# A change to a kernel

A Trainium2 kernel in raw Bass. Each change is traced through the code before it is run; then its result is given, and at the end why.

## The inputs

From the reference program:

~~~python
D_MODEL = 1024
BATCH = 1
SEQ = 1024
DEPTH = 1
N_META = 16
DN_HEAD_DIM = 128
DN_HEADS = D_MODEL // DN_HEAD_DIM
DN_KEY_DIM = DN_HEADS * DN_HEAD_DIM
DN_VAL_DIM = DN_HEADS * DN_HEAD_DIM
QKV_DIM = 2 * DN_KEY_DIM + DN_VAL_DIM
DN_CONV = 4
CHUNK = 64
LEAD_PAD = (-N_META) % CHUNK
POOL_GROUPS = 4
POOL_WINDOWS = (2, 4, 8, 16)
POOL_GROUP_DIM = D_MODEL // 8
POOL_WIDTH = POOL_GROUPS * POOL_GROUP_DIM
POOL_OUT_GROUP = D_MODEL // POOL_GROUPS
N_BRANCHES = 2
SPLIT_SIZES = (QKV_DIM, DN_VAL_DIM, DN_HEADS, DN_HEADS, POOL_WIDTH, N_BRANCHES * D_MODEL)
IN_DIM = QKV_DIM + DN_VAL_DIM + 2 * DN_HEADS + POOL_WIDTH + N_BRANCHES * D_MODEL
D_FF = 256 * ((8 * D_MODEL // 3 + 255) // 256)
FFN_CONV = 3
NORM_EPS = 1e-6
kernel_name = 'hybrid_gdn_pool_meta_block'
_drawn_inputs = setup_inputs
def setup_inputs(seed: int = 0) -> dict:
    key = jax.random.key(seed)
    ks = jax.random.split(key, 16)
    f32 = jnp.float32
    def normal(k, shape, scale):
        return jax.random.normal(k, shape, f32) * scale
    x = normal(ks[0], (BATCH, SEQ, D_MODEL), 1.0)
    meta_tokens = normal(ks[1], (N_META, D_MODEL), 1.0)
    norm_mix = 1.0 + normal(ks[2], (DEPTH, D_MODEL), 0.02)
    w_in = normal(ks[3], (DEPTH, D_MODEL, IN_DIM), D_MODEL ** -0.5)
    conv_qkv = normal(ks[4], (DEPTH, DN_CONV, QKV_DIM), DN_CONV ** -0.5)
    a_log = jnp.log(jax.random.uniform(ks[5], (DEPTH, DN_HEADS), f32, 1.0, 16.0))
    dt = jnp.exp(jax.random.uniform(ks[6], (DEPTH, DN_HEADS), f32, math.log(1e-3), math.log(1e-1)))
    dt_bias = dt + jnp.log(-jnp.expm1(-dt))
    head_norm = 1.0 + normal(ks[7], (DEPTH, DN_HEAD_DIM), 0.02)
    w_pool = normal(ks[8], (DEPTH, POOL_GROUPS, POOL_GROUP_DIM, POOL_OUT_GROUP), POOL_GROUP_DIM ** -0.5)
    pool_scale = 1.0 + normal(ks[9], (DEPTH, D_MODEL), 0.02)
    w_out = normal(ks[10], (DEPTH, D_MODEL, D_MODEL), D_MODEL ** -0.5)
    norm_ffn = 1.0 + normal(ks[11], (DEPTH, D_MODEL), 0.02)
    w_up = normal(ks[12], (DEPTH, D_MODEL, 2 * D_FF), D_MODEL ** -0.5)
    conv_ffn = normal(ks[13], (DEPTH, FFN_CONV, 2 * D_FF), FFN_CONV ** -0.5)
    w_down = normal(ks[14], (DEPTH, D_FF, D_MODEL), D_FF ** -0.5)
    norm_final = 1.0 + normal(ks[15], (D_MODEL,), 0.02)
    return {'x': x, 'meta_tokens': meta_tokens, 'norm_mix': norm_mix, 'w_in': w_in,
            'conv_qkv': conv_qkv, 'a_log': a_log, 'dt_bias': dt_bias, 'head_norm': head_norm,
            'w_pool': w_pool, 'pool_scale': pool_scale, 'w_out': w_out, 'norm_ffn': norm_ffn,
            'w_up': w_up, 'conv_ffn': conv_ffn, 'w_down': w_down, 'norm_final': norm_final}
def setup_inputs(seed=0):
    import zlib
    import numpy as np
    out = dict(_drawn_inputs(seed))
    spreads = {}
    factors = {'norm_mix': 3.842,
     'head_norm': 27.535,
     'pool_scale': 22.164,
     'norm_ffn': 15.14,
     'norm_final': 8.173}
    for name, (base, spread) in spreads.items():
        noise = np.random.default_rng([zlib.crc32(name.encode()), seed]).standard_normal(out[name].shape)
        drawn = base * np.exp(spread * noise) if base else spread * noise
        out[name] = __import__('jax').numpy.asarray(drawn.astype(out[name].dtype))
    for name, factor in factors.items():
        out[name] = (out[name] * factor).astype(out[name].dtype)
    return out
~~~

## The kernel

This version passes the check below. Parts that the changes do not touch are left out, as marked.

~~~python
from contextlib import ExitStack
import numpy as np
import concourse.bass as bass
from concourse import mybir
F32 = mybir.dt.float32
F32R = mybir.dt.float32r
ACT = mybir.ActivationFunctionType
ALU = mybir.AluOpType
AX_X = mybir.AxisListType.X
P = 128
D = 1024
SEQ = 1024
META = 16
KT = D // P
T = META + SEQ
HEADS = 8
CH = 128
# ... lines 18 to 20 left out
HALO = 2
# ... lines 22 to 54 left out
SLOTS = 3
# ... lines 56 to 77 left out
STEPS = ["P1", "TKN", "V", "TKB", "GROW", "KK", "TQ", "TKG", "O", "SU", "QK", "TQD", "OT"]
DOUBLING = []
# ... lines 80 to 82 left out
LAST_Y = DOUBLING[-1]
TOP_X = DOUBLING[-2]
HALF = CH // 2
SQ = CH // 4
assert LEVELS == [SQ // 2, SQ, HALF] and SQ == 32
PREP_STEPS = [s for s in STEPS if s not in REC and s not in DOUBLING]
FORM = {"TKN": ("kn", 0), "TKB": ("kb", 1), "TQ": ("qn", 0), "TKG": ("kg", 1), "TQD": ("qd", 0)}
PIECES = [(0, 3), (3, 6), (6, 8)]
FEATURE_HALVES = slice(0, KT // 2), slice(KT // 2, KT)
FILLS = {"P1": 2, "TKN": 0, "V": 1, "TKB": 0, "GROW": 1, "KK": 2, "TQ": 2, "TKG": 2, "O": 2, "SU": 2, "QK": 1,
         "TQD": 2, "OT": 3, "X0": 1, "Y0": 2, "X1": 1, "Y1": 1, "X2": 1, "Y2": 1}
assert sum(FILLS.values()) == 9 * len(PIECES) and FILLS["P1"] < len(PIECES)
FIRST_PLAN = ["TKN", ("pool", 0), "TKB", ("pool", 1), "GROW", ("pool", 2), ("pool", 3), "KK", ("pool", 4), "TQ",
# ... lines 96 to 114 left out
def pieces_after(name):
    first = sum(FILLS[s] for s in STEPS[:STEPS.index(name)])
    return range(first, first + FILLS[name])
def units_after(name):
    return [p // len(PIECES) for p in pieces_after(name) if p % len(PIECES) == len(PIECES) - 1]
def hybrid_block(nc, x, meta_tokens, norm_mix, w_in, conv_qkv, a_log, dt_bias, head_norm, w_pool,
                 pool_scale, w_out, norm_ffn, w_up, conv_ffn, w_down, norm_final, consts, out):
    with ExitStack() as ctx:
        def sem(name):
            return ctx.enter_context(nc.semaphore(name))
# ... lines 125 to 127 left out
        def at(name, shape, dt, offset=None):
# ... lines 129 to 174 left out
        names = ["knt", "qnt", "kbt", "nmx", "ex", "at_m"]
        live = ["qdt", "kgt", "kd", "vb", "qkm", "rr", "vv", "st", "ots"]
        (tk, form, knt, qnt, kbt, nmx, ex, at_m, bds, rrs, tth, blk, sol, upd, zs, gs, yl, qdt, kgt, kd, vb, qkm, rr,
         vv, st, ots) = plan(
            [("tk", [P, QKV_TILES, P], F32), ("form", [P, 2, HEADS, P], F32)]
            + [(n, [P, HEADS, P], F32) for n in names]
            + [("bds", [P, HEADS, SQ], F32), ("rrs", [P, HEADS, SQ], F32), ("tth", [HALF, HEADS, HALF], F32)]
# ... lines 182 to 186 left out
        xms = nmx[:, :, HALF:HALF + SQ]
        tts = nmx[:, :, HALF + SQ:P]
# ... lines 189 to 205 left out
        db = ctx.enter_context(nc.psum_tensor("db", [P, 4, 512], F32))
# ... lines 207 to 215 left out
        def square(p):
            return slice(SQ * p, SQ * (p + 1))
# ... lines 218 to 223 left out
        def first(n):
            return isinstance(n, int) and n == 0
        s_const = sem("s_const")
        s_zero = sem("s_zero")
# ... lines 228 to 272 left out
        s_ps = {n: sem(f"s_ps_{n}") for n in STEPS}
        s_ev = {n: sem(f"s_ev_{n}") for n in STEPS}
# ... lines 275 to 289 left out
        s_yg = sem("s_yg")
# ... lines 291 to 325 left out
        def heads(m, h):
            return m[:, h * HEADS // 2:(h + 1) * HEADS // 2, :]
        def dbank(name, h):
            return db[:, 2 * (STEPS.index(name) % 2) + h, :].rearrange("p (m c) -> p m c", m=HEADS // 2)
        def side(m):
            return slice(m % 2 * HALF, m % 2 * HALF + HALF)
        def tbank(b, n):
            return db[:, b, :].rearrange("p (k c) -> p k c", k=4)[:, :, 0:n]
        block = ctx.enter_context(nc.Block())
        @block.sync
        def _(sp):
            def load_w(n, src, i=0, per=3, wide=False):
                if n >= SLOTS:
                    sp.wait_ge(s_wlo, n - SLOTS + 1 + per * i)
                dst = w_raw[:, n % SLOTS, :]
                if not wide:
                    dst = dst.rearrange("p (k c) -> p k c", k=KT)
                sp.dma_start(dst, src).then_inc(s_w[n % SLOTS], 16)
            def cols(w, c0):
                return w[0, :, bass.ds(c0, P)].rearrange("(k p) c -> p k c", p=P)
# ... lines 346 to 377 left out
            def invert(c):
                sp.wait_ge(s_ev["KK"], 2 * c + 2)
                for p in range(P // SQ):
                    sp.dma_start(by_rows(blk_d)[square(p)], at_m[square(p), :, square(p)]).then_inc(s_bst, 16)
# ... lines 382 to 389 left out
            for j, c0 in enumerate((Z_COL, GA_COL, GB_COL)):
                load_w(W_ZG + j, cols(w_in, c0))
# ... lines 392 to 394 left out
            sp.wait_ge(s_zero, 4)
# ... lines 396 to 405 left out
            with sp.Fori(0, HEADS - 1) as i:
                for j, c0 in enumerate((Z_COL, GA_COL, GB_COL)):
                    load_w(W_ZG + 3 + j, cols(w_in, c0 + P + P * i), i)
# ... lines 409 to 417 left out
            def load_y(b, src, dst):
                o, w = OBLOCKS[b]
                sp.dma_start(dst[b % 2][:, :, :], src[:, o:o + w].rearrange("(k p) t -> p k t", p=P)
                             ).then_inc((s_ygin if dst is yg else s_yin)[b % 2], 16)
# ... lines 422 to 426 left out
            sp.wait_ge(s_ev["QK"], 2 * NCH)
            sp.wait_ge(s_ps["TQD"], 2 * NCH)
# ... lines 429 to 431 left out
            sp.wait_ge(s_ps[LAST_Y], 2 * (NCH - 1))
# ... lines 433 to 435 left out
            sp.wait_ge(s_ps["O"], 2 * NCH)
# ... lines 437 to 475 left out
        def _(pool):
            pool.memset(tiny[:, :], 0.0)
            pool.drain()
            pool.memset(eps_t, EPS).then_inc(s_zero, 1)
            pool.memset(prow[:, :, :], 0.0)
            pool.memset(ab_beta[:, :], 0.0)
            pool.memset(ab_g[:, :], 0.0).then_inc(s_zero, 1)
            pool.wait_ge(s_zero, 2)
# ... lines 484 to 486 left out
            def rows(v):
                return v.rearrange("o (i p) -> (o i) p", p=P)
            cf = conv_ffn.rearrange("o j (i p) -> (o j i) p", p=P)
            for dst, src in ((prow[0:R_PSC, 0, :], conv_qkv.rearrange("o j (i p) -> (o j i) p", p=P)),
                             (prow[R_PSC:R_PSC + 8, 0, :], rows(pool_scale)),
                             (prow[R_HN:R_HN + 1, 0, :], head_norm),
                             (prow[0:88, 1, :], cf[0:88, :]), (prow[0:44, 2, :], cf[88:132, :])):
                pool.dma_start(dst, src).then_inc(s_prow, 16)
            def w_low(n, i=0, per=3):
                pool.wait_ge(s_whi, n + 1 + per * i)
                pool.tensor_tensor(w_lo[:, n % SLOTS, :], w_raw[:, n % SLOTS, :],
                                   w_hi[:, n % SLOTS, :].bitcast(F32), ALU.subtract).then_inc(s_wlo, 1)
            pool.memset(xb[:, :, 0:3], 0.0)
            pool.memset(sl[:, 0:PAD], 0.0)
            pool.memset(px[:, 0:16], 0.0)
            pool.memset(pa[:, 0:16], 0.0)
            pool.memset(pb[:, 0:16], 0.0).then_inc(s_zero, 1)
            w_low(W_AB)
            w_low(W_QKV)
            w_low(W_QKV + 1)
            for j in range(2, 5):
                w_low(W_QKV + j)
            with pool.Fori(0, QKV_TILES // 3 - 1) as i:
                for j in range(5, 8):
                    w_low(W_QKV + j, i)
            for n in range(W_QKV + QKV_TILES + 2, W_ZG):
                w_low(n)
            def mask(c):
                pool.tensor_tensor(nmx[:, :, :], per_head(factor(GCUM, c)),
                                   over_heads(cst[:, C_NEG:C_NEG + P]), ALU.add).then_inc(s_nm, 1)
            def state_parts(c):
                pool.tensor_tensor(kd[:, :, :], tk[:, HEADS:2 * HEADS, :], per_head(factor(FKD, c)),
                                   ALU.mult).then_inc(s_kd, 1)
                pool.tensor_tensor(vb[:, :, :], tk[:, 2 * HEADS:, :], per_head(factor(FV, c)),
                                   ALU.mult).then_inc(s_vb, 1)
            def substitute(c):
                n = BLKS * HEADS
                low = blk[0:n, :].rearrange("p (r c) -> p r c", c=SUB)
                inv = sol[0:n, :].rearrange("p (r c) -> p r c", c=SUB)
                pool.memset(sol[0:n, :], 0.0)
                pool.drain()
                pool.memset(sol[0:n, ::SUB + 1], 1.0)
                pool.drain()
                pool.wait_ge(s_blk, 32 * c + 32)
                for j in range(SUB - 1):
                    rest = SUB - 1 - j
                    out = upd[0:n, 0:rest * (j + 1)].rearrange("p (r c) -> p r c", c=j + 1)
                    pool.tensor_tensor(out, low[:, j, j + 1:].unsqueeze(2).broadcast_to([n, rest, j + 1]),
                                       inv[:, j, 0:j + 1].unsqueeze(1).broadcast_to([n, rest, j + 1]), ALU.mult)
                    pool.drain()
                    t = pool.tensor_tensor(inv[:, j + 1:, 0:j + 1], inv[:, j + 1:, 0:j + 1], out, ALU.subtract)
                    if j < SUB - 2:
                        pool.drain()
                t.then_inc(s_sol, 1)
            pool.wait_ge(s_plo, 4)
            mask(0)
            pool.memset(tth[:, :, :], 0.0)
            pool.memset(bds[:, :, :], 0.0).then_inc(s_zero, 1)
            w_low(W_ZG)
            w_low(W_ZG + 1)
            substitute(0)
            w_low(W_ZG + 2)
            pool.wait_ge(s_gfree, U_ZG)
            pool.wait_ge(s_yb[0], 16 * 4)
# ... lines 551 to 556 stand in the diff
                pool.memset(heads(st, h), 0.0).then_inc(s_ev["SU"], 1)
            with pool.Fori(0, HEADS) as i:
                pool.wait_ge(s_ev[LAST_Y], 2 * i + 2)
                mask(i + 1)
                substitute(i + 1)
                pool.wait_ge(s_ps["SU"], 2 * i + 2)
                pool.wait_ge(s_ps["OT"], 2 * i + 2)
                pool.wait_ge(s_tk, 16 * i + 32)
                state_parts(i + 1)
                for j in range(3):
                    w_low(W_ZG + 3 + j, i)
            for n in range(3, KT):
                w_low(W_OUT + n)
            for j in range(4):
                w_low(W_UP0 + j)
            with pool.Fori(0, FFN_ITERS - 1) as i:
                for j in range(6):
                    w_low(W_FFN + j, i, 6)
            w_low(W_LAST)
            w_low(W_LAST + 1)
        @block.tensor
        def _(pe):
            def w_ready(n, i=0, per=3):
                pe.wait_ge(s_wlo, n + 1 + per * i)
            def unit(n, bank, o, w, k0=0, k1=KT):
                for k in range(k0, k1):
                    w1, w2 = (v[:, n % SLOTS, k * P:(k + 1) * P] for v in (w_hi, w_lo))
                    u1, u2 = (v[:, k, o:o + w] for v in (u_hi, u_lo))
                    for m, (wt, u) in enumerate(((w1, u1), (w1, u2), (w2, u1))):
                        mm = pe.matmul(gb[:, bank, 0:w], wt, u, start=(k == 0 and m == 0),
                                       stop=(k == KT - 1 and m == 2))
                return mm
            def turn_tokens(j):
                pe.wait_ge(s_xs, j + 1)
                n = META if j == 0 else P
                for h in range(2):
                    if j >= 2:
                        pe.wait_ge(s_u, 2 * (j - 2) + h + 1)
                    for k in range(4 * h, 4 * h + 4):
                        t = pe.transpose(db[:, 2 * (j % 2) + h, k % 4 * P:k % 4 * P + n],
                                         xs[0:n, j % 2, k * P:(k + 1) * P], cst[0:n, C_ID:C_ID + n])
                    t.then_inc(s_nt, 1)
            pe.wait_ge(s_const, 16)
            for j in range(FIRST_TOKENS[0] + 1):
                turn_tokens(j)
            later = list(range(FIRST_TOKENS[0] + 1, KT + 1))
            for b, (o, w) in enumerate(BLOCKS):
                for n in range(3):
                    q = 3 * b + n
                    w_ready(W_AB + n)
                    if q >= 3:
                        pe.wait_ge(s_gfree, q - 2)
                    for hf in range(2):
                        if later:
                            turn_tokens(later.pop(0))
# ... lines 612 to 626 left out
            def turn(n, first=False):
                pe.wait_ge(s_sl, n + 1)
                if not first:
                    pe.wait_ge(s_tm, n)
                for r, (c0, c1) in enumerate(((0, 4), (4, 8), (8, NCH))):
                    for c in range(c0, c1):
                        t = pe.transpose(db[:, r, (c - c0) * P:(c - c0 + 1) * P], sl[:, c * P:(c + 1) * P], ident)
# ... lines 634 to 638 left out
            with pe.Fori(0, QKV_TILES // 3 - 1) as i:
                for j in range(3, 6):
                    project(W_QKV + j, U_QKV + 3 * j, i)
                    turn(3 * i + j - 1)
            for g in range(4):
                project(W_POOL + g, U_POOL + 3 * g)
                if g == 0:
                    turn(QKV_TILES - 1)
                    pe.wait_ge(s_const, 32)
                    pe.wait_ge(s_ab, 1)
                    pe.wait_ge(s_prm, 3)
                    for c in range(NCH):
                        for m, src in enumerate((ab_beta, ab_g)):
                            t = pe.transpose(mb[:, (m * NCH + c) * 16:(m * NCH + c + 1) * 16],
                                             src[:, c * P:(c + 1) * P], cst[0:16, C_ID:C_ID + 16])
                    t.then_inc(s_abT, 1)
                elif g == 1:
                    pe.wait_ge(s_gtok, 1)
                    pe.matmul(mb[:, 288:288 + NCH * HEADS], cst[:, C_CUM:C_CUM + P], gtok[:, :], start=True, stop=True)
                    pe.matmul(mb[:, 360:360 + NCH * HEADS], cst[:, C_CUM + P - 1:C_CUM + P].broadcast_to([P, P]),
                              gtok[:, :], start=True, stop=True).then_inc(s_gcum, 1)
            def project_pool(q):
                g, j = GROUPS[q // 2], q
                w_ready(W_WPOOL)
                pe.wait_ge(s_plo, q // 2 + 1)
                ws = slice(g * 2 * P + (j % 2) * P, g * 2 * P + (j % 2 + 1) * P)
                w1, w2 = (v[:, W_WPOOL % SLOTS, ws] for v in (w_hi, w_lo))
                for b, (o, w) in enumerate(OBLOCKS):
                    pe.wait_ge(s_gfree, U_WPOOL - 3 + 3 * j + b + 1)
                    u1, u2 = (v[:, g, OFF + o:OFF + o + w] for v in (p_hi, p_lo))
                    for m, (wt, u) in enumerate(((w1, u1), (w1, u2), (w2, u1))):
                        mm = pe.matmul(gb[:, b, 0:w], wt, u, start=(m == 0), stop=(m == 2))
                    mm.then_inc(s_g, 1)
            def settled():
                pe.wait_ge(s_const, 32)
            def step(name, c, freed):
                bank = 2 * (STEPS.index(name) % 2)
                def each(inputs, op, tiles=False):
                    for h in range(2):
                        if tiles:
                            settled()
                        if freed:
                            pe.wait_ge(s_ev[freed[0]], freed[1] + h + 1)
                        for s, v in inputs:
                            pe.wait_ge(s, v + h + 1)
                        for m in range(4):
                            t = op(db[:, bank + h, m * P:(m + 1) * P], 4 * h + m)
                        t.then_inc(s_ps[name], 1)
                def squares(inputs, op):
                    for h in range(2):
                        settled()
                        if freed:
                            pe.wait_ge(s_ev[freed[0]], freed[1] + h + 1)
                        for s, v in inputs:
                            pe.wait_ge(s, v + h + 1)
# ... lines 694 to 699 stand in the diff
                    return lambda o, m: pe.matmul(o, a[:, m, :], b[:, m, :], start=True, stop=True)
                done = {n: (s_ev[n], 2 * (c - 1) if n in DOUBLING and n != LAST_Y else 2 * c) for n in STEPS}
                if name in FORM:
                    f, n = FORM[name]
                    pe.wait_ge(s_form[f], c + 1)
                    each([], turned(form[:, n]))
                elif name == "GROW":
# ... lines 707 to 715 stand in the diff
                    def lower(o, m):
                        for p in range(P // SQ):
                            t = pe.matmul(o[square(p), :], at_m[square(p), m, square(p)], bds[square(p), m, :],
                                          start=True, stop=True)
                        return t
                    squares([done["KK"]], lower)
                elif name == "Y0":
                    def upper(o, m):
                        for p in range(P // SQ):
                            t = pe.matmul(o[square(p), :], xms[square(p), m, :], rrs[square(p), m, :],
                                          start=True, stop=True)
                        return t
                    squares([done["X0"]], upper)
                elif name == "X1":
                    settled()
                    pe.wait_ge(s_tt, c)
                    def left_squares(o, m):
                        for p in (0, 2):
                            t = pe.matmul(o[square(p + 1), :], at_m[square(p), m, square(p + 1)], tts[square(p), m, :],
                                          start=True, stop=True)
                        return t
                    squares([], left_squares)
                elif name == "Y1":
                    def right_squares(o, m):
                        for p in (0, 2):
                            pe.matmul(o[square(p), :], xms[square(p + 1), m, :], rrs[square(p + 1), m, :],
                                      start=True, stop=True)
                        return pe.matmul(o[square(1), :], rrs[square(1), m, :], xms[square(1), m, :],
                                         start=True, stop=True)
                    squares([done["X1"], done["Y0"]], right_squares)
                elif name == TOP_X:
                    settled()
                    pe.wait_ge(s_rd, c + 1)
                    each([done["Y1"]], lambda o, m: pe.matmul(
                        o[side(m), 0:HALF], at_m[0:HALF, m, HALF:], tth[:, m, :], start=True, stop=True), True)
                elif name == LAST_Y:
                    each([done[TOP_X]], lambda o, m: pe.matmul(
                        o[side(m), 0:HALF], nmx[HALF:, m, 0:HALF], rr[HALF:, m, HALF:], start=True, stop=True), True)
                elif name == "P1":
                    pe.wait_ge(s_ev["SU"], 2 * c + 2)
                    each([done["TKG"]], product(kgt, st))
                elif name == "V":
                    pe.wait_ge(s_rd, c + 1)
                    each([done["P1"], done[LAST_Y]], product(rr, orx))
                elif name == "O":
                    def both(o, m):
                        pe.matmul(o, qdt[:, m, :], st[:, m, :], start=True, stop=False)
                        return pe.matmul(o, qkm[:, m, :], vv[:, m, :], start=False, stop=True)
                    each([done["V"], done["QK"], done["TQD"]], both)
                elif name == "SU":
                    pe.wait_ge(s_kd, c + 1)
                    each([done["V"]], product(kd, vv))
                elif name == "OT":
                    pe.wait_ge(s_on, c + 1)
                    each([], turned(orx))
# ... lines 771 to 779 left out
            pe.wait_ge(s_ev["QK"], 2)
            pe.wait_ge(s_ev["TQD"], 2)
# ... lines 782 to 795 left out
            with pe.Fori(0, HEADS) as i:
                for k, name in enumerate(STEPS):
                    held = same_banks(name, STEPS[:k])
                    c = i if name in REC else i + 1
                    if not held:
                        freed = (LAST_Y, 2 * i)
                    elif held[-1] in REC:
                        freed = (held[-1], 2 * i + 2 if held[-1] == "SU" else 2 * i)
                    else:
                        freed = (held[-1], 2 * i if held[-1] in DOUBLING else 2 * i + 2)
                    step(name, c, freed)
# ... lines 807 to 810 left out
            def back(j):
                n, c0 = (HALO, 0) if j == 0 else (P, HALO + (j - 1) * P)
                for h in range(2):
                    if j >= 1:
                        pe.wait_ge(s_h2, 2 * (j - 1) + h + 1)
                    for k in range(4):
                        t = pe.transpose(db[0:n, h, k * P:(k + 1) * P], ht[:, 4 * h + k, c0:c0 + n], ident)
                    t.then_inc(s_h2T, 1)
            def forth(j):
                n = HALO if j == 0 else P
                pe.wait_ge(s_hx, j + 1)
                for h in range(2):
                    if j >= 1:
                        pe.wait_ge(s_u2, 2 * (j - 1) + h + 1)
                    for k in range(4 * h, 4 * h + 4):
                        t = pe.transpose(db[:, 2 + h, k % 4 * P:k % 4 * P + n], hx[0:n, j % 2, k * P:(k + 1) * P],
# ... lines 827 to 829 left out
            for kind, *tile in OUT_PLAN:
# ... lines 831 to 849 left out
                elif kind == "back":
                    if tile[0] == 0:
                        pe.wait_ge(s_ev["OT"], 2 * NCH)
                        pe.wait_ge(s_ev["O"], 2 * NCH)
# ... lines 854 to 862 left out
            def down_part(n, u, q):
# ... lines 864 to 866 left out
                for m, (a, wt) in enumerate(((a1, w1), (a1, w2), (a2, w1))):
                    mm = pe.matmul(db[:, u % 4, :], a, wt, start=(q == 0 and m == 0), stop=(q == 1 and m == 2))
# ... lines 869 to 898 left out
        def _(act):
# ... lines 900 to 902 left out
            def root(j, n, src, junk, done):
                act.activation(junk, src, ACT.Square, accum_out=nss[0:n, j:j + 1])
                act.drain()
                act.activation(nss[0:n, j:j + 1], nss[0:n, j:j + 1], ACT.Sqrt, bias=eps_t[0:n, :],
                               scale=1.0 / D).then_inc(done, 1)
# ... lines 908 to 923 left out
            act.wait_ge(s_zero, 1)
            act.activation(tiny[:, 56:57], eps_t, ACT.Sqrt)
            norm_root(0)
            for j in range(KT + 1):
                if j < KT:
                    norm_root(j + 1)
                n, c0 = (META, 0) if j == 0 else (P, META + (j - 1) * P)
                for h in range(2):
                    act.wait_ge(s_nt, 2 * j + h + 1)
                    act.activation(u_hi[:, 4 * h:4 * h + 4, c0:c0 + n], tbank(2 * (j % 2) + h, n),
# ... lines 934 to 936 left out
                elif j == 6:
                    act.wait_ge(s_hd, 32)
                    act.wait_ge(s_zero, 3)
# ... lines 940 to 963 left out
            def silu(n):
                act.wait_ge(s_conv, n + 1)
                if not first(n):
                    act.wait_ge(s_tmps, 3 * n)
                act.activation(sl[:, PAD:], cacc[:, :], ACT.Silu).then_inc(s_sl, 1)
            def by_tokens(n, squared):
                if not first(n):
                    act.wait_ge(s_spill, 16 * n)
                if squared and not first(n):
                    act.wait_ge(s_ssq, n)
                for r, (c0, c1) in enumerate(((0, 4), (4, 8), (8, NCH))):
                    act.wait_ge(s_tmps, 3 * n + r + 1)
                    if squared:
                        q = act.activation(sq[:, c0:c1, :].rearrange("p c d -> p (c d)"), db[:, r, 0:(c1 - c0) * P],
                                           ACT.Square)
                    t = act.activation(tm[:, c0:c1, :].rearrange("p c d -> p (c d)"), db[:, r, 0:(c1 - c0) * P],
# ... lines 980 to 1055 left out
            def copy_halves(name, dst, c):
                for h in range(2):
                    act.wait_ge(s_ps[name], 2 * c + h + 1)
                    act.activation(heads(dst, h), dbank(name, h), ACT.Copy).then_inc(s_ev[name], 1)
            def act_step(name, c):
                if name == "TQ":
                    copy_halves(name, qnt, c)
                elif name == "TKN":
                    copy_halves(name, knt, c)
# ... lines 1065 to 1068 left out
                elif name == "GROW":
                    for h in range(2):
                        act.wait_ge(s_ev[name], 2 * c + h + 1)
                        act.activation(heads(ex, h), heads(ex, h), ACT.Exp).then_inc(s_dec, 1)
                elif name == "Y0":
                    act.wait_ge(s_ps["V"], 2 * c)
# ... lines 1075 to 1082 left out
                elif name == "O":
                    for h in range(2):
                        act.wait_ge(s_ps[name], 2 * c + h + 1)
                        act.activation(heads(ots, h), dbank(name, h), ACT.Square).then_inc(s_osq, 1)
                        act.activation(heads(orx, h), dbank(name, h), ACT.Copy).then_inc(s_ev[name], 1)
# ... lines 1088 to 1090 left out
                elif name == "OT":
                    copy_halves(name, ots, c)
                    act.wait_ge(s_ev[name], 2 * c + 2)
# ... lines 1094 to 1129 left out
            def y_high(b):
                o, w = OBLOCKS[b]
                for hf in range(2):
                    ks = slice(4 * hf, 4 * hf + 4)
                    act.wait_ge(s_y1, 2 * b + hf + 1)
                    act.activation(u_hi[:, ks, o:o + w], yo[b % 2][:, ks, :], ACT.Copy).then_inc(s_yhi, 1)
            def high2(j):
                n, c0 = (HALO, 0) if j == 0 else (P, HALO + (j - 1) * P)
                for h in range(2):
                    act.wait_ge(s_hnt, 2 * j + h + 1)
                    act.activation(u_hi[:, 4 * h:4 * h + 4, c0:c0 + n], tbank(2 + h, n), ACT.Copy).then_inc(s_u2hi, 1)
# ... lines 1141 to 1168 left out
            def take(j, before, i=0):
                dst = xg if j % 2 == 0 else xv
                for b, (o, w) in enumerate(OBLOCKS):
                    act.wait_ge(s_g, before + b + 1 + 12 * i)
                    act.activation(dst[:, o:o + w], gb[:, b, 0:w], ACT.Copy).then_inc(s_gfree, 1)
            def gate(p):
                act.wait_ge(s_cg, p + 1)
                if not first(p):
# ... lines 1177 to 1217 left out
            for hf in range(2):
                cols = slice(hf * SEQ // 2, (hf + 1) * SEQ // 2)
# ... lines 1220 to 1225 left out
        def _(dve):
            def drain():
                dve.drain()
            def scale(j):
# ... lines 1230 to 1233 left out
                dve.scalar_tensor_tensor(xs[0:n, j % 2, :], xt[0:n, j % 3, :], nss[0:n, j:j + 1], gmix[0:n, :],
                                         ALU.mult, ALU.mult).then_inc(s_xs, 1)
            dve.wait_ge(s_gmix, 32)
            scale(0)
            for j in range(KT + 1):
                if j < KT:
                    scale(j + 1)
                n, c0 = (META, 0) if j == 0 else (P, META + (j - 1) * P)
                for h in range(2):
                    dve.wait_ge(s_uhi, 2 * j + h + 1)
                    dst = slice(4 * h, 4 * h + 4), slice(c0, c0 + n)
                    dve.tensor_tensor(u_lo[:, dst[0], dst[1]], tbank(2 * (j % 2) + h, n),
                                      u_hi[:, dst[0], dst[1]].bitcast(F32), ALU.subtract).then_inc(s_u, 1)
            dve.wait_ge(s_prm, 3)
            taps = 4
            def conv(n, slot, taken=None):
                dve.wait_ge(s_gfree, U_QKV + 3 * n + 3 if taken is None else taken)
                if not first(n):
# ... lines 1252 to 1254 left out
                dve.tensor_scalar(cacc[:, :], xb[:, slot, 3:3 + T], tap(taps - 1), None, ALU.mult)
                for j in range(taps - 2, -1, -1):
                    drain()
                    t = dve.scalar_tensor_tensor(cacc[:, :], xb[:, slot, j:j + T], tap(j), cacc[:, :],
                                                 ALU.mult, ALU.add)
# ... lines 1260 to 1264 left out
            dve.wait_ge(s_zero, 3)
# ... lines 1266 to 1278 left out
            dve.tensor_scalar(ab_g[:, PAD:], ab_g[:, PAD:], hdp[:, 2:3], -1.0, ALU.mult, ALU.mult).then_inc(s_ab, 1)
# ... lines 1280 to 1286 left out
                dve.wait_ge(s_gcum, 1)
                dve.tensor_copy(gflat(GCUM), mb[:, 288:288 + NCH * HEADS])
                drain()
                dve.tensor_tensor(gtmp[:, 0, :], mb[:, 360:360 + NCH * HEADS], gflat(GCUM), ALU.subtract).then_inc(s_gsb, 1)
            def factors():
                dve.wait_ge(s_exp, 1)
                dve.reciprocal(ssq[:, 0:2 * HEADS, :], ssq[:, 0:2 * HEADS, :])
                drain()
                rq = ssq[:, 0:HEADS, :].rearrange("p h c -> p c h")
                rk = ssq[:, HEADS:2 * HEADS, :].rearrange("p h c -> p c h")
                eg = gtmp[:, 1, :].rearrange("p (c h) -> p c h", h=HEADS)
                el = gtmp[:, 2, :].rearrange("p (c h) -> p c h", h=HEADS)
                dve.tensor_scalar(fac[:, FQ], rq, float(P) ** -0.5, None, ALU.mult)
                dve.tensor_copy(fac[:, FK], rk)
                dve.tensor_tensor(fac[:, FKD], rk, el, ALU.mult)
                dve.tensor_tensor(fac[:, FKB], rk, fac[:, FV], ALU.mult)
                drain()
                dve.tensor_tensor(fac[:, FQD], fac[:, FQ], eg, ALU.mult)
                dve.tensor_tensor(fac[:, FKG], fac[:, FKB], eg, ALU.mult).then_inc(s_fac, 1)
                drain()
            def scaled(f, n, src, kind, c):
                dve.tensor_tensor(form[:, n], tk[:, src * HEADS:(src + 1) * HEADS, :], per_head(factor(kind, c)),
                                  ALU.mult).then_inc(s_form[f], 1)
            def forms_first(c):
                dve.tensor_copy(gcur, factor(GCUM, c)).then_inc(s_gcp, 1)
                dve.wait_ge(s_tk, 16 * c + 16)
                scaled("kn", 0, 1, FK, c)
                scaled("kb", 1, 1, FKB, c)
            for q, g in enumerate(GROUPS):
                if q:
                    dve.wait_ge(s_phi, q)
                dve.wait_ge(s_gfree, U_POOL + 3 * q + 3)
                src = px
                for k in range(g + 1):
                    dst = (pa, pb)[k % 2]
                    dve.tensor_tensor(dst[:, 16:], src[:, 16:], src[:, 16 - 2 ** k:16 + T - 2 ** k], ALU.add)
                    drain()
                    src = dst
                dst = pool_out(g)
                dve.tensor_scalar(dst[:, 16:], src[:, 16:], 1.0 / WINDOWS[g], None, ALU.mult)
                drain()
                dve.tensor_tensor(dst[:, 16:32], dst[:, 16:32], cst[:, C_INV + 16 * g:C_INV + 16 * g + 16], ALU.mult)
                drain()
                dve.tensor_tensor(dst[:, 16:], dst[:, 16:], px[:, 16:], ALU.subtract).then_inc(s_pw, 1)
                dve.wait_ge(s_phi, q + 1)
                dve.tensor_tensor(p_lo[:, g, :], dst[:, 16:], p_hi[:, g, :].bitcast(F32),
                                  ALU.subtract).then_inc(s_plo, 1)
                drain()
                if q == 0:
                    cumulate()
                elif q == 1:
                    factors()
                elif q == 2:
                    forms_first(0)
            def halves(name, turns, op, out_sem):
# ... lines 1342 to 1347 stand in the diff
                if name == "TKN":
                    dve.wait_ge(s_ps[name], 2 * c + 2)
                elif name == "TKB":
                    halves(name, c, lambda h: dve.tensor_copy(heads(kbt, h), dbank(name, h)), s_ev[name])
                elif name == "GROW":
                    dve.wait_ge(s_nm, c + 1)
                    halves(name, c, lambda h: dve.tensor_tensor(heads(ex, h), dbank(name, h), heads(nmx, h),
                                                                ALU.subtract), s_ev[name])
                elif name == "KK":
# ... lines 1357 to 1371 stand in the diff
                    dve.transpose(rrs[:, :, :], bds[:, :, :]).then_inc(s_rr, 1)
                elif name == "X0":
                    dve.wait_ge(s_ps[name], 2 * c)
                    dve.tensor_tensor(xms, dsquares(name), cst[:, C_LV:C_LV + SQ].unsqueeze(1).broadcast_to(
                        [P, HEADS, SQ]), ALU.mult).then_inc(s_ev[name], 2)
                elif name == "Y0":
                    dve.wait_ge(s_ps[name], 2 * c)
                    dve.tensor_tensor(rrs[:, :, :], rrs[:, :, :], dsquares(name), ALU.subtract).then_inc(s_ev[name], 2)
                    drain()
                    dve.transpose(tts, rrs[:, :, :]).then_inc(s_tt, 1)
                elif name == "X1":
                    dve.wait_ge(s_ps[name], 2 * c)
                    for p in (1, 3):
                        t = dve.tensor_copy(xms[square(p), :, :], dsquares(name)[square(p), :, :])
                    t.then_inc(s_ev[name], 2)
                elif name == "Y1":
                    dve.wait_ge(s_rd, c + 1)
                    dve.wait_ge(s_ps[name], 2 * c)
                    dve.tensor_scalar(tth[square(1), :, square(0)], dsquares(name)[square(1), :, :], -1.0, None, ALU.mult)
                    for p in (0, 2):
                        t = dve.tensor_scalar(rr[square(p), :, square(p + 1)], dsquares(name)[square(p), :, :], -1.0, None,
                                              ALU.mult)
                    t.then_inc(s_ev[name], 2)
                elif name == TOP_X:
                    for h in range(2):
                        dve.wait_ge(s_ps[name], 2 * (c - 1) + h + 1)
                        for m in range(2):
                            t = dve.tensor_copy(heads(nmx, h)[HALF:, m::2, 0:HALF],
                                                dbank(name, h)[side(m), m::2, 0:HALF])
                        t.then_inc(s_ev[name], 1)
                elif name == LAST_Y:
                    for h in range(2):
                        dve.wait_ge(s_ps[name], 2 * (c - 1) + h + 1)
                        for m in range(2):
                            t = dve.tensor_scalar(heads(rr, h)[0:HALF, m::2, HALF:],
                                                  dbank(name, h)[side(m), m::2, 0:HALF], -1.0, None, ALU.mult)
                        t.then_inc(s_ev[name], 1)
                elif name == "P1":
                    dve.wait_ge(s_vb, c + 1)
                    halves(name, c, lambda h: dve.tensor_tensor(heads(orx, h), heads(vb, h), dbank(name, h),
                                                                ALU.subtract), s_ev[name])
                elif name == "O":
                    dve.wait_ge(s_ps[name], 2 * c + 2)
                    dve.tensor_tensor(st[:, :, :], st[:, :, :], per_head(factor(EGT, c)), ALU.mult)
                    dve.wait_ge(s_osq, 2 * c + 2)
                    dve.tensor_reduce(oss, ots[:, :, :], AX_X, ALU.add).then_inc(s_oss, 1)
                elif name == "SU":
                    drain()
                    halves(name, c, lambda h: dve.tensor_tensor(heads(st, h), heads(st, h), dbank(name, h),
                                                                ALU.add), s_ev[name])
                elif name == "TQD":
                    output_scale(c - 1)
            def output_scale(c):
                dve.wait_ge(s_ort, c + 1)
                dve.reciprocal(orr, orr)
                drain()
                dve.wait_ge(s_ev["O"], 2 * c + 2)
                dve.tensor_tensor(orx[:, :, :], orx[:, :, :], per_head(orr), ALU.mult).then_inc(s_on, 1)
# ... lines 1430 to 1433 left out
            dve.wait_ge(s_zero, 5)
            for p in range(P // SQ):
                t = dve.transpose(rr[square(p), :, square(p)], bds[square(p), :, :])
            t.then_inc(s_ev[LAST_Y], 2)
            dve.drain().then_inc(s_rd, 1)
            def gated(u, i):
                t, b = divmod(u, 3)
                o, w = OBLOCKS[b]
                if t == 0:
                    dve.wait_ge(s_zsig, 3 * i + b + 1)
                    dve.scalar_tensor_tensor(zs[:, o:o + w], zs[:, o:o + w], gain(R_HN, 1), gb[:, b, 0:w],
                                             ALU.mult, ALU.mult).then_inc(s_zfree, 1)
                elif u == 5:
                    dve.wait_ge(s_gfree, U_ZG + 6 * i + 3)
                    dve.tensor_tensor(zs[:, :], zs[:, :], gs[:, :], ALU.mult).then_inc(s_zg, 1)
                elif u == 8:
                    dve.wait_ge(s_gfree, U_ZG + 6 * i + 6)
                    dve.wait_ge(s_yl, 16 * i + 16)
                    dve.tensor_tensor(gs[:, :], gs[:, :], yl[:, :], ALU.mult).then_inc(s_gg, 1)
            dve.wait_ge(s_ev["SU"], 2)
# ... lines 1454 to 1460 left out
            def y_product(b):
                s = b % 2
                dve.wait_ge(s_yin[s], 32 * (b // 2 + 1))
                for ks in FEATURE_HALVES:
                    dve.tensor_tensor(yo[s][:, ks, :], yo[s][:, ks, :], yz[s][:, ks, :], ALU.mult)
# ... lines 1466 to 1485 left out
            def residual(j):
                n = HALO if j == 0 else P
                for h in range(2):
                    dst = h2m[:, h * 512:(h + 1) * 512] if j == 0 else h2[:, j - 1, h * 512:(h + 1) * 512]
                    dve.wait_ge(s_h2x[j // 3], 32 if j < 3 else 16)
                    dve.wait_ge(s_h2T, 2 * j + h + 1)
                    dve.tensor_tensor(dst, dst, db[0:n, h, :], ALU.add).then_inc(s_h2, 1)
            def scale2(j):
# ... lines 1494 to 1497 left out
                dve.scalar_tensor_tensor(hx[0:n, j % 2, :], h2m[:, :] if j == 0 else h2[:, j - 1, :], nss[0:n, j:j + 1],
                                         gffn[0:n, :], ALU.mult, ALU.mult).then_inc(s_hx, 1)
            dve.wait_ge(s_gffn, 16)
            def low2(j):
                n, c0 = (HALO, 0) if j == 0 else (P, HALO + (j - 1) * P)
                for h in range(2):
                    dve.wait_ge(s_u2hi, 2 * j + h + 1)
                    dst = slice(4 * h, 4 * h + 4), slice(c0, c0 + n)
                    dve.tensor_tensor(u_lo[:, dst[0], dst[1]], tbank(2 + h, n),
                                      u_hi[:, dst[0], dst[1]].bitcast(F32), ALU.subtract).then_inc(s_u2, 1)
# ... lines 1508 to 1515 left out
            def conv3(dst, src, f, done, c0=0, c1=SEQ):
                def tap(j):
                    return prm[:, bass.ds(R_CF + j * 2 * FT + f, 1)]
                dve.tensor_scalar(dst[:, c0:c1], src[:, c0 + 2:c1 + 2], tap(2), None, ALU.mult)
                drain()
                dve.scalar_tensor_tensor(dst[:, c0:c1], src[:, c0 + 1:c1 + 1], tap(1), dst[:, c0:c1], ALU.mult, ALU.add)
                drain()
                dve.scalar_tensor_tensor(dst[:, c0:c1], src[:, c0:c1], tap(0), dst[:, c0:c1], ALU.mult,
                                         ALU.add).then_inc(done, 1)
            def conv3_between(dst, src, f, done, i):
                def tap(j):
                    return prm[:, bass.ds(R_CF + j * 2 * FT + f, 1)]
                dve.tensor_scalar(dst[:, :], src[:, 2:SEQ + 2], tap(2), None, ALU.mult)
                add_down(i, 0, 1)
                drain()
                dve.scalar_tensor_tensor(dst[:, :], src[:, 1:SEQ + 1], tap(1), dst[:, :], ALU.mult, ALU.add)
                add_down(i, 1, 2)
                drain()
                dve.scalar_tensor_tensor(dst[:, :], src[:, 0:SEQ], tap(0), dst[:, :], ALU.mult,
                                         ALU.add).then_inc(done, 1)
                add_down(i, 2, 3)
            def hidden(p, taken, more=3, downs=None):
                dve.wait_ge(s_gfree, taken)
                if not first(p):
# ... lines 1540 to 1548 left out
                dve.tensor_tensor(cv[:, :], cv[:, :], sg[:, :], ALU.mult).then_inc(s_act, 1)
# ... lines 1550 to 1552 left out
            def add_down(i, u0, u1):
                for u in range(u0, u1):
                    t, half = divmod(u, 2)
                    dve.wait_ge(s_dn, 16 * i + u + 1)
                    dst = h2[:, t, half * 512:(half + 1) * 512]
                    dve.tensor_tensor(dst, dst, db[:, u % 4, :], ALU.add).then_inc(s_dnfree, 1)
# ... lines 1559 to 1569 left out
            for hf in range(2):
                c0, c1 = hf * SEQ // 2, (hf + 1) * SEQ // 2
                dve.wait_ge(s_gfree, U_FFN - 1 + hf + 12 * (FFN_ITERS - 1))
                conv3(cv, xv, 2 * FT - 1, s_cv, c0, c1)
                drain()
                dve.wait_ge(s_sg, FT)
                dve.tensor_tensor(cv[:, c0:c1], cv[:, c0:c1], sg[:, c0:c1], ALU.mult).then_inc(s_act, 1)
            for hf in range(2):
                c0, c1 = hf * SEQ // 2, (hf + 1) * SEQ // 2
                dve.wait_ge(s_ahi, FT + hf)
                dve.tensor_tensor(a_lo[:, 1, c0:c1], cv[:, c0:c1], a_hi[:, 1, c0:c1].bitcast(F32),
                                  ALU.subtract).then_inc(s_alo, 1)
            def final(t):
# ... lines 1583 to 1587 left out
                dve.scalar_tensor_tensor(fino[:, t % OUT_SLOTS, :], h2[:, t, :], nss[:, t:t + 1], fing[:, :],
                                         ALU.mult, ALU.mult).then_inc(s_fin, 1)
# ... lines 1590 to 1595 left out
def kernel(**inputs):
# ... lines 1597 to 1601 left out
    arrays = {f"in_{n}": np.ascontiguousarray(inputs[n]) for n in names}
# ... lines 1603 to 1609 left out
~~~

## The check

Each version is built for the chip and then run in the instruction-level simulator with its race detector on. The run must end, and the outputs must be finite and agree with the reference within bounds. A version can fail by a data race, a semaphore race, a deadlock, NaN or inf, wrong values, a read of memory that it has not written, or a refusal by the build. The simulator fills memory that was never written with NaN and refuses most reads of bytes that still belong to an earlier tile. The race detector takes semaphore waits and drains, with what follows from them, as order. Queue order serves between TensorE's matmuls and transposes, except in the row-tile case below; on another engine it does not order a compute instruction's write after an earlier compute instruction's read, whatever the distance. It also counts as data races, when nothing orders them, two engines on one PSUM bank and 32-partition quadrant, reads included; two matmuls from different row tiles of one tiling mode into one bank and quadrant; and two Pool instructions in which different Q7 cores both read or both write the same 16 partitions, the cores being counted from each operand's start partition. A wait on an engine's compute instruction covers its earlier compute instructions. Most reads of SBUF or PSUM bytes last written under another tensor's name are refused, padding included.

## Change 1, to the kernel above

~~~diff
--- before.py
+++ after.py
@@ -551,6 +551,7 @@
             pool.wait_ge(s_yb[1], 16 * 4)
             pool.memset(rr[:, :, :], 0.0).then_inc(s_zero, 1)
             pool.memset(gs[:, 0:1], 0.0).then_inc(s_yg, 16)
+            pool.memset(qkm[:, :, 0:HALF], 0.0).then_inc(s_zero, 1)
             pool.wait_ge(s_tk, 16)
             state_parts(0)
             for h in range(2):
@@ -694,6 +695,19 @@
                         for m in range(4 * h, 4 * h + 4):
                             t = op(db[:, bank, m * SQ:(m + 1) * SQ], m)
                         t.then_inc(s_ps[name], 1)
+                def pairs(inputs, a, b):
+                    for h in range(2):
+                        if freed:
+                            pe.wait_ge(s_ev[freed[0]], freed[1] + h + 1)
+                        for s, v in inputs:
+                            pe.wait_ge(s, v + h + 1)
+                        for m in range(4 * h, 4 * h + 4, 2):
+                            for c0 in (0, HALF):
+                                for e in range(2):
+                                    o = db[:, bank + h, (m + e) % 4 * P:((m + e) % 4 + 1) * P]
+                                    t = pe.matmul(o[side(e) if c0 == 0 else side(1 - e), c0:],
+                                                  a[:, m + e, c0:c0 + HALF], b[:, m + e, c0:], start=True, stop=True)
+                        t.then_inc(s_ps[name], 1)
                 def turned(src):
                     return lambda o, m: pe.transpose(o, src[:, m, :], ident)
                 def product(a, b):
@@ -707,9 +721,9 @@
                     pe.wait_ge(s_gcp, c + 1)
                     each([], lambda o, m: pe.transpose(o, gcur[:, m:m + 1].broadcast_to([P, P]), ident))
                 elif name == "KK":
-                    each([done["TKN"], done["TKB"]], product(knt, kbt))
+                    pairs([done["TKN"], done["TKB"]], knt, kbt)
                 elif name == "QK":
-                    each([done["TQ"]], product(knt, qnt))
+                    pairs([done["TQ"]], knt, qnt)
                 elif name == "X0":
                     settled()
                     pe.wait_ge(s_rr, c)
@@ -1342,6 +1356,14 @@
                 for h in range(2):
                     dve.wait_ge(s_ps[name], 2 * turns + h + 1)
                     op(h).then_inc(out_sem, 1)
+            def decayed(dst, name, h):
+                d, x, o = heads(dst, h), heads(ex, h), dbank(name, h)
+                for c0 in (0, HALF):
+                    rows = slice(c0, c0 + HALF)
+                    for e in range(2):
+                        t = dve.tensor_tensor(d[rows, e::2, c0:], o[side(e) if c0 == 0 else side(1 - e), e::2, c0:],
+                                              x[rows, e::2, c0:], ALU.mult)
+                return t
             def dsquares(name):
                 return db[:, 2 * (STEPS.index(name) % 2), 0:HEADS * SQ].rearrange("p (m c) -> p m c", m=HEADS)
             def dve_step(name, c):
@@ -1357,15 +1379,16 @@
                     for h in range(2):
                         dve.wait_ge(s_dec, 2 * c + h + 1)
                         dve.wait_ge(s_ps[name], 2 * c + h + 1)
-                        dve.tensor_tensor(heads(at_m, h), dbank(name, h), heads(ex, h), ALU.mult).then_inc(s_ev[name], 1)
+                        decayed(at_m, name, h).then_inc(s_ev[name], 1)
                     scaled("qn", 0, 0, FQ, c)
                     scaled("kg", 1, 1, FKG, c)
                 elif name == "TQ":
                     dve.wait_ge(s_ps[name], 2 * c + 2)
                     scaled("qd", 0, 0, FQD, c)
                 elif name == "QK":
-                    halves(name, c, lambda h: dve.tensor_tensor(heads(qkm, h), dbank(name, h), heads(ex, h),
-                                                                ALU.mult), s_ev[name])
+                    if first(c):
+                        dve.wait_ge(s_zero, 6)
+                    halves(name, c, lambda h: decayed(qkm, name, h), s_ev[name])
                 elif name == "OT":
                     dve.wait_ge(s_bd, 16 * (c + 1) + 16)
                     dve.wait_ge(s_rd, c + 1)
~~~

### Trace

1. The hunks, in order.
- Hunk 1 (Pool): adds `pool.memset(qkm[:, :, 0:HALF], 0.0).then_inc(s_zero, 1)` after the `gs` memset.
- Hunk 2 (PE): new `pairs`, with matmuls of 64 output partitions into `db[:, bank + h]`, incrementing `s_ps[name]`.
- Hunk 3 (PE): KK and QK call `pairs` instead of `each`.
- Hunk 4 (DVE): new `decayed`, four `tensor_tensor` per half, reading `db` and `ex`, writing `at_m` or `qkm`.
- Hunk 5 (DVE): KK and QK use `decayed`. QK waits `s_zero` >= 6 when `first(c)`.

2. Count of `s_zero`. The printed increments are all on Pool: `eps_t` (1), `ab_g` (2), `pb` (3), `bds` (4), `rr` (5), and now `qkm` (6). This agrees with `dve.wait_ge(s_zero, 5)` before the transposes into `rr` and with `act.wait_ge(s_zero, 3)`. The new increment comes after the fifth, so the old waits keep their meaning. Value 6 is reached only by the new memset.

3. Does the wait for 6 close a cycle? The memset for 6 sits behind the same waits as the memset for 5: `s_gfree` >= `U_ZG` and `s_yb[0]`, `s_yb[1]` >= 64. DVE waited for 5 at `dve.wait_ge(s_zero, 5)`, which is printed after left-out lines 1430 to 1433. Those lines probably hold the first plan with QK of chunk 0. If so, DVE now needs Pool past `s_gfree` and `s_yb` before QK(0), which is earlier than before. `qkm` is in the `live` list beside `rr`, and `rr` is zeroed only after `s_yb`. If `qkm` shares bytes with the pool-phase buffers, the old QK(0) write to `qkm` also had to follow them. PE waits `s_ev["QK"]` >= 2 at line 780, and the position of the `project_pool` calls relative to it is left out. No printed line forms a cycle.

4. Is `first(c)` true for QK(0)? `first` is `isinstance(n, int) and n == 0`. QK is a preparation step, and in the PE loop it runs with `c = i + 1`. Chunk 0 is therefore done ahead of the loop, as `pe.wait_ge(s_ev["QK"], 2)` shows, with a plain integer 0. The wait is emitted once. O(0) reads `qkm` after `done["QK"]`, which follows `s_zero` 6, so the memset is ordered before every PE read of `qkm`.

5. Overlap of the memset with DVE writes. The memset covers all rows, columns 0:64. `decayed` writes rows 0:64 × columns 0:128 and rows 64:128 × columns 64:128. The overlap, rows 0:64 × columns 0:64, is written by DVE after the wait for 6. Rows 64:128 × columns 0:64 stay zero in every chunk. No printed line writes `qkm` otherwise. SP waits `s_ev["QK"]` >= 2·NCH and `s_ps["O"]` >= 2·NCH before later loads.

6. Pool neighbours. The new memset follows `pool.memset(gs[:, 0:1], ...)` and `pool.memset(rr...)`, and precedes `state_parts(0)`, which writes `kd` and `vb`. All operands start at partition 0 with 128 partitions, so each Q7 core keeps its own 16 partitions. The tensors are distinct members of one `plan`. One side effect: `s_yg` is incremented before the `qkm` memset, which concerns only `gs`.

7. `pairs` by hand, h = 0, m = 0.
- c0 = 0, e = 0: out `o[0:64, 0:128]` of head 0, lhsT `knt[:, 0, 0:64]` (K 128, M 64), rhs `b[:, 0, 0:128]`.
- c0 = 0, e = 1: head 1, out partitions 64:128, columns 128:256 of the bank.
- c0 = 64, e = 0: head 0, `side(1)` = 64:128, columns 64:128, lhsT columns 64:128, N = 64.
- c0 = 64, e = 1: head 1, `side(0)` = 0:64, columns 192:256.
For head 0 the upper rows lie on partitions 0:64 and the lower-right block on 64:128. For head 1 they are swapped, and the two writes use disjoint partitions. With m = 2 heads 2 and 3 fill columns 256:512. With h = 1, m = 4 and 6, `(m + e) % 4` gives slots 0 to 3 of `bank + 1`.

8. PSUM bits. Each matmul has `start=True, stop=True`. The Trainium skill, PSUM — Partial Sum Buffer, says a first matmul clears bits but not data over the bank on the quadrants written. Nothing accumulates here, so earlier results in the bank survive.

9. Row tiles. All new matmuls contract over 128 partitions from partition 0, so they share one row tile and differ only in column tile. The conflict rule concerns different row tiles of one tiling mode. TOP_X uses K = 64 rows, M = 64, which is another mode. `pairs` omits `settled()`, whose body is `pe.wait_ge(s_const, 32)`, already met. The bank's previous user is covered by the `freed` wait, kept as in `each`; that evacuation followed the previous user's matmuls through `s_ps`. Output starts 0 and 64 are legal column positions.

10. `decayed` by hand. `dbank` gives [128, 4, 128]. For c0 = 0, e = 0 it reads `o[0:64, 0::2, 0:]`, local heads 0 and 2, which step 7 wrote. For e = 1 it reads `o[64:128, 1::2, 0:]` into rows 0:64. For c0 = 64, e = 0 it reads `o[64:128, 0::2, 64:]`; for e = 1 `o[0:64, 1::2, 64:]` into rows 64:128. Each read matches a written block. Columns 0:64 of the lower-right partitions are stale and never read. The `ex` rows equal the destination rows.

11. Legality on DVE. One input is PSUM and one is SBUF, so the rule of VectorE: DVE Perf Modes in the Trainium skill about two SBUF inputs in different quadrants does not apply. The SBUF input and output start together, at 0 or 64. The PSUM start differs by 64 for e = 1, with 64 partitions each. The four writes are disjoint. `then_inc` on the last covers the earlier three.

12. Is the dropped block needed? `ex` = exp(`dbank` − `nmx`), and `nmx` carries `C_NEG`, a mask whose contents are left out. The printed readers of `at_m` are `at_m[square(p), :, square(p)]`, `at_m[square(p), m, square(p)]`, `at_m[square(p), m, square(p + 1)]` for p = 0, 2, and `at_m[0:HALF, m, HALF:]`. All lie on or above the diagonal blocks, inside what `decayed` writes. So the stored form is upper triangular. For `qkm`, `knt` as lhsT puts key tokens on rows and query tokens on columns. Causality zeroes rows 64:128 × columns 0:64, which the memset supplies. The unwritten lower-left block of `at_m` has no printed reader.

13. Waits on `ex`, `at_m` and `qkm`. The KK waits on `s_dec` and `s_ps` are unchanged, as are the increments per half. The DVE writes are subsets of the old writes at the same points.

14. Weighing. Indices, masks and counts agree, and no certain fault appears. The riskiest new access is the Pool memset of `qkm`, closed against DVE and PE by `dve.wait_ge(s_zero, 6)`. Possible faults remain: a cycle through that wait, or an overlap of `qkm` with pool-phase bytes, both depending on left-out lines. The forecast is a pass.

Verdict before the run: it passes the check (chance of passing: 70 in 100).

### Result

The version passed the check. It also gave the right result on a Trainium2 chip.

## Why change 1 passed

A near version failed with a data race:

~~~text
RaceCondition: Serialization hazard (Pool instruction with Q7 core 4 writing SBUF partitions 64-79 then Pool instruction with Q7 core 0 writing SBUF partitions 64-79): the earlier instruction is Pool instruction #92 and engine Pool is only synchronized with Pool instructions through #88 when the current instruction issues; two Q7 cores both reading, or both writing, the same 16 SBUF partitions at the same time can corrupt data and hang the Pool engine (seen on trn2 hardware). Make the Pool engine wait for the earlier instruction's completion before it issues the current one.
Earlier instruction:
[cut]
~~~

From that version to this one:

~~~diff
--- before.py
+++ after.py
@@ -552,5 +552,5 @@
             pool.memset(rr[:, :, :], 0.0).then_inc(s_zero, 1)
             pool.memset(gs[:, 0:1], 0.0).then_inc(s_yg, 16)
-            pool.memset(qkm[HALF:, :, 0:HALF], 0.0).then_inc(s_zero, 1)
+            pool.memset(qkm[:, :, 0:HALF], 0.0).then_inc(s_zero, 1)
             pool.wait_ge(s_tk, 16)
             state_parts(0)
~~~

The weakest place is the new Pool memset of `qkm`. Only rows 64:128, columns 0:64 need the zero, since `decayed` writes the rest. The near version zeroed just that block with `pool.memset(qkm[HALF:, :, 0:HALF], 0.0)`.

The deciding rule comes from the check and its message: Q7 cores are counted from the operand's start partition, and two Pool instructions may not have different cores writing the same 16 partitions without a wait. A start at 64 gave partitions 64-79 to core 0. Instruction #92, likely the `gs` or `rr` memset just before, wrote them from core 4. Pool was synchronized only through #88.

`pool.memset(qkm[:, :, 0:HALF], 0.0)` starts at partition 0, like the `rr` and `gs` memsets, so core 4 keeps 64-79. That shared start also protects those two from each other. The wider memset overlaps rows 0:64, which `decayed` writes, and `dve.wait_ge(s_zero, 6)` orders that.

On trn2 this has been seen to corrupt data and hang the engine, as the message says; the near version was not run on a chip.

The trace in hindsight. Step 6 decided it: the start at partition 0 keeps each Q7 core on its partitions. It took the shape of `gs` and the `factor` operand from left-out lines. Step 14 picked the right access but closed it only with `s_zero` 6, not with the start partition.

Step 3 guessed at the left-out first plan, step 4 at `REC`, and step 12 inferred the mask `C_NEG` from the readers of `at_m`. Step 11 gave no rule allowing the PSUM input 64 partitions off the output; the build and the chip run accepted it. The pass settles both doubts of step 14 for the check: no cycle through the wait, and no unordered overlap of `qkm` with pool-phase bytes.

To carry over. When a Pool instruction is added beside other Pool instructions with no wait between them, compare the start partitions of their operands. The check counts Q7 cores from each start, so a write starting at 64 next to a write of those partitions starting at 0 is reported as a race.
